# A change to a kernel

A Trainium2 kernel in raw Bass. Each change is traced through the code before it is run; then its result is given, and at the end why.

## The inputs

From the reference program:

~~~python
D_MODEL = 1024
BATCH = 1
SEQ = 256
DEPTH = 1
N_BRANCH = 4
BRANCH_W = D_MODEL // 4
POOL_WINDOWS = (2, 4, 8, 16)
POOL_GROUPS = len(POOL_WINDOWS)
POOL_GW = BRANCH_W // POOL_GROUPS
SG_HEADS = 4
SG_CHUNK = 128
SG_HD = BRANCH_W // SG_HEADS
CONV_WIDTH = 31
ATT_HEADS = 4
ATT_HD = BRANCH_W // ATT_HEADS
ATT_BLOCK = 128
COL_SIZES = (
    BRANCH_W,
    2 * BRANCH_W,
    2 * BRANCH_W,
    BRANCH_W,
    BRANCH_W,
    BRANCH_W,
    ATT_HEADS,
    N_BRANCH * D_MODEL,
)
COL_TOTAL = int(sum(COL_SIZES))
COL_SPLITS = tuple(int(i) for i in np.cumsum(COL_SIZES)[:-1])
N_EXPERTS = 64
TOP_K = 6
N_GROUPS = 8
TOPK_GROUPS = 4
EXPERT_FF = 256
SHARED_FF = 256
ROUTE_SCALE = 2.5
MOE_CHUNK = 128
EPS = 1e-6
N_MOD = 6
kernel_name = "hybrid_pool_sgmlp_conformer_fox_moe_adaln"
_drawn_inputs = setup_inputs
def setup_inputs(seed: int = 0) -> dict:
    key = jax.random.key(seed)
    ks = jax.random.split(key, 32)
    f32 = jnp.float32
    n = lambda i, shape: jax.random.normal(ks[i], shape, dtype=f32)
    L, D, E = DEPTH, D_MODEL, N_EXPERTS
    return {
        "x": n(0, (BATCH, SEQ, D)),
        "c": n(1, (BATCH, D)),
        "w_in": n(2, (L, D, COL_TOTAL)) * D ** -0.5,
        "b_f": 3.0 + 0.5 * n(3, (L, ATT_HEADS)),
        "pool_w": n(4, (L, POOL_GROUPS, POOL_GW, POOL_GW)) * POOL_GW ** -0.5,
        "pool_scale": 1.0 + 0.1 * n(5, (L, BRANCH_W)),
        "sg_ln_g": 1.0 + 0.1 * n(6, (L, BRANCH_W)),
        "sg_ln_b": 0.02 * n(7, (L, BRANCH_W)),
        "sg_w": n(8, (L, SG_HEADS, SG_CHUNK, SG_CHUNK)) * (0.5 * SG_CHUNK ** -0.5),
        "sg_b": 1.0 + 0.1 * n(9, (L, SG_HEADS, SG_CHUNK)),
        "conv_w": n(10, (L, CONV_WIDTH, BRANCH_W)) * CONV_WIDTH ** -0.5,
        "conv_b": 0.02 * n(11, (L, BRANCH_W)),
        "conv_ln_g": 1.0 + 0.1 * n(12, (L, BRANCH_W)),
        "conv_ln_b": 0.02 * n(13, (L, BRANCH_W)),
        "w_branch": n(14, (L, N_BRANCH, BRANCH_W, D)) * BRANCH_W ** -0.5,
        "w_out": n(15, (L, D, D)) * D ** -0.5,
        "mix_norm_g": 1.0 + 0.1 * n(16, (L, D)),
        "ffn_norm_g": 1.0 + 0.1 * n(17, (L, D)),
        "ada_w": n(18, (L, D, N_MOD * D)) * (0.5 * D ** -0.5),
        "ada_b": 0.02 * n(19, (L, N_MOD * D)),
        "router_w": n(20, (L, D, E)) * D ** -0.5,
        "router_bias": 0.01 * n(21, (L, E)),
        "exp_w1": n(22, (L, E, D, EXPERT_FF)) * D ** -0.5,
        "exp_w3": n(23, (L, E, D, EXPERT_FF)) * D ** -0.5,
        "exp_w2": n(24, (L, E, EXPERT_FF, D)) * EXPERT_FF ** -0.5,
        "shared_w1": n(25, (L, D, SHARED_FF)) * D ** -0.5,
        "shared_w3": n(26, (L, D, SHARED_FF)) * D ** -0.5,
        "shared_w2": n(27, (L, SHARED_FF, D)) * SHARED_FF ** -0.5,
        "final_norm_g": 1.0 + 0.1 * n(28, (D,)),
    }
def setup_inputs(seed=0):
    import zlib
    import numpy as np
    out = dict(_drawn_inputs(seed))
    spreads = {}
    factors = {'sg_ln_g': 3.095, 'sg_ln_b': 26.535, 'conv_b': 3.527, 'conv_ln_b': 3.761}
    for name, (base, spread) in spreads.items():
        noise = np.random.default_rng([zlib.crc32(name.encode()), seed]).standard_normal(out[name].shape)
        drawn = base * np.exp(spread * noise) if base else spread * noise
        out[name] = __import__('jax').numpy.asarray(drawn.astype(out[name].dtype))
    for name, factor in factors.items():
        out[name] = (out[name] * factor).astype(out[name].dtype)
    return out
~~~

## The kernel

This version passes the check below. Parts that the changes do not touch are left out, as marked.

~~~python
from contextlib import ExitStack
import concourse.bass as bass
from concourse import mybir
F32 = mybir.dt.float32
I32 = mybir.dt.int32
F32R = mybir.dt.float32r
ALU = mybir.AluOpType
ACT = mybir.ActivationFunctionType
AX = mybir.AxisListType.X
P = 128
D = 1024
T = 256
TB = T // P
KD = D // P
BW = 256
NB = 4
HEADS = 4
HD = BW // HEADS
TAPS = 31
E = 64
# ... lines 21 to 25 left out
CAP = 32
PAIRS = E // 2
MAX_PASS = P // CAP
EPS = 1e-6
NEG = -1e30
COL = {"pool": 0, "sg_u": 256, "sg_v": 512, "conv_a": 768, "conv_g": 1024, "q": 1280, "k": 1536,
       "v": 1792, "f": 2048, "gate": 2052}
RING_PAIRS = 2
SLOTS = 6 * RING_PAIRS
STEPS = PAIRS // RING_PAIRS
GROUP = 4
# ... lines 37 to 42 stand in the diff
CONV_AT = 4
LAG = 3
AHEAD = 2
N_GATE = 16
N_EARLY = 8
ADA_AT = [0, 2, 1, 3, 4, 5, 8, 9, 6, 7, 10, 11]
CONV_FIRST = 15
def unit_plan():
    units = [("ada", i) for i in range(8)] + [("mix", i) for i in range(8)]
    for g in range(N_GATE):
# ... lines 53 to 63 left out
CONST = {"ident": 128, "upper": 128, "strict": 128, "ones": 256,
         "fold": 64, "inv": 512, "iota": CAP, "thr": 3, "mask": 384}
C_AT, C_W = {}, 0
for _n, _w in CONST.items():
    C_AT[_n] = C_W
    C_W += _w
C_EARLY = C_AT["upper"]
PARAM = {"c": 8, "mix_g": 8, "shift_b": 8, "scale_b": 8, "pool_scale": 2, "conv_b": 2, "conv_g": 2, "conv_beta": 2,
         "conv_w": 2 * TAPS, "b_f": 1}
P_AT, P_W = {}, 0
for _n, _w in PARAM.items():
    P_AT[_n] = P_W
    P_W += _w
MISC = {"wf": KD * HEADS, "sg_w": HEADS * P, "pool_w": 2 * P, "sg_g": BW, "sg_beta": BW, "sg_bias": 2 * T}
# ... lines 78 to 82 left out
def decoder_layer(nc, a, out):
    with ExitStack() as ctx:
        def sb(name, shape, dt=F32):
            return ctx.enter_context(nc.sbuf_tensor(name, shape, dt))
        def sem(name):
            return ctx.enter_context(nc.semaphore(name))
# ... lines 89 to 98 left out
                    return flat
                names = "abcd"[:len(shape)]
                pattern = "p (" + " ".join(names) + ") -> p " + " ".join(names)
                return flat.rearrange(pattern, **{x: d for x, d in zip(names, shape)})
            return carve
        ring = sb("ring", [P, SLOTS, UNIT])
# ... lines 105 to 129 stand in the diff
        wsum = sb("wsum", [P, TB])
        most = sb("most", [P, 3])
        over = sb("over", [P, 3])
        n_pass = sb("n_pass", [P, 1], I32)
        top8 = sb("top8", [P, TB, 8])
        def mi(name, pattern, **kw):
            return misc[:, M_AT[name]:M_AT[name] + MISC[name]].rearrange(pattern, **kw)
        wf = mi("wf", "p (k h) -> p k h", h=HEADS)
        sgw = mi("sg_w", "p (h t) -> p h t", h=HEADS)
# ... lines 139 to 145 left out
        reg2 = h2_hT[:, 0:2 * D]
        part = reg2[:, :].rearrange("p (i n) -> p i n", i=4)
        scale_b = reg2[:, 0:D]
        probT = reg2[:, 0:HEADS * 384].rearrange("p (h t) -> p h t", h=HEADS)
        h2 = reg2[:, :].rearrange("p (b d) -> p b d", b=TB)
        reg3 = sb("reg3", [P, 2 * D])
        c3 = carver(reg3, 2 * D)
        zv, tv, zu, tu = c3(TB, BW), c3(TB, BW), c3(2, T), c3(2, T)
        gate_m, scale_f = reg3[:, 0:D], reg3[:, D:2 * D]
        final_g = scale_f
        reg4 = sb("reg4", [P, 2 * D])
        prob = reg4[:, 0:HEADS * 384].rearrange("p (h t) -> p h t", h=HEADS)
        gate_f, shift_f = reg4[:, 0:D], reg4[:, D:2 * D]
        with ExitStack() as mixing:
            def early(name, shape):
                return mixing.enter_context(nc.sbuf_tensor(name, shape, F32))
            reg1 = early("reg1", [P, 2 * D])
            xn = reg1[:, :].rearrange("p (b d) -> p b d", b=TB)
            qa = reg1[0:KA, 0:D].rearrange("p (h t) -> p h t", h=HEADS)
            ka = reg1[0:KA, D:2 * D].rearrange("p (h t) -> p h t", h=HEADS)
            merged = reg1[:, :].rearrange("p (k t) -> p k t", k=KD)
            W5 = 5 * (PP + T)
            reg5 = early("reg5", [P, W5])
            junk = reg5[:, 0:D]
            c5 = carver(reg5, W5)
            w2s, w4s, w8s = c5(2, PP + T), c5(2, PP + T), c5(PP + T)
            W6 = 8284
# ... lines 173 to 179 stand in the diff
            sig_c = c6(2, T)
            mean_c, rs_c = sig_c[:, 0, :], sig_c[:, 1, :]
# ... lines 182 to 197 stand in the diff
            return xg[:, k // 2, k % 2 * GROUP + m, :] if parity else xg[:, m, k % 2 * GROUP + k // 2, :]
# ... lines 199 to 204 stand in the diff
        score, sel, gt, eq = cr(TB, E), cr(TB, E), cr(TB, E), cr(TB, E)
        pre, picked, pos, gates = cr(TB, E), cr(TB, E), cr(TB, E), cr(TB, E)
        cm = carver(gate_m, D)
        top = cm(TB, GROUPS, 8)
        gs, gt_g, eq_g, pre_g = (cm(TB, GROUPS) for _ in range(4))
        hidT_s = cm(TB, 2, P)
        ch = carver(shift_f, D)
        sg1, th, hid = ch(FF), ch(FF), ch(FF)
        bank = [ctx.enter_context(nc.psum_tensor(f"bank{i}", [P, 512], F32)) for i in range(8)]
        B_UNIT = [0, 1]
        B_CAST = [3, 3, 3, 3, 3, 3, 3, 2]
        B_OUT = [0, 1, 2, 3]
        B_GATH, B_HID, B_Y = 4, 5, [6, 7]
        B_FIRST = [6, 3]
        B_SCORE = [0, 1]
# ... lines 220 to 225 stand in the diff
        names = """x_in const_in par_in misc_in late_in bias_in v_step a_step p_step
            final_in c_sig c_rep x_sq x_var x_rstd xn_done xT_done ada_done ada_read col_done acc_step ac_done h_done
            unit_done f_done f_read exp_f cum_done cum_rows  conv_done
            q_done k_done tv_done sigv_done v_var v_rstd vn_done tu_done sigu_done
            sgw_done sg_done sg_y pooled_done pool_mm pool_y zero_done
            csum_done conv_c cvar_done conv_var conv_rstd conv_n conv_sig conv_y
            logits_done logit_done exp_done prob_done pT_done pT_read av_done av_y
            gb_done merged_done branch_done acc_done cast_done cast_read out_mm
            x2_done x2_sq x2_var x2_rstd h2_done h2T_done h2T_read
            part_done rest_done sc_half sc_read sc_mm score_done picked_done rank_done npass_done sh_done sh_sig sh_hid sh_T sh_TT sw2_in
            take_built pair_gates gate_mm slot_gated gathered gath_read first_read sig1_done th_done hid_done turn_done turn_read
            sw2_gated give_read y0_done y_gated y_top y_split pos_next sum_done x3_sq x3_var x3_rstd fin_done stored""".split()
        S = {n: sem(n) for n in names}
        unit_read = [sem(f"unit_read{b}") for b in range(2)]
        def cn(name, lo=0, hi=None):
            at = C_AT[name]
            return const[:, at + lo:at + (CONST[name] if hi is None else hi)]
        def pr(name, lo=0, hi=None):
            at = P_AT[name]
            return par[:, at + lo:at + (PARAM[name] if hi is None else hi)]
# ... lines 246 to 250 left out
            def link(ins):
                count[0] += 1
                ins.then_inc(s, 1)
                eng.wait_ge(s, count[0])
            return link
        def source(u):
# ... lines 257 to 260 left out
            if kind in ("mix", "gate"):
                c = COL[MIX[i]] if kind == "mix" else COL["gate"] + (i % 4) * D + (i // 4) * 256
# ... lines 263 to 268 left out
        def used_up(u):
            kind, i = u
            return {"ada": (S["ada_done"], i + 1) if i < N_EARLY else (S["acc_done"], i - N_EARLY + 1), "mix": (S["unit_done"], i + 1), "gate": (S["unit_done"], 9 + i),
                    "branch": (S["branch_done"], 4 * i + 4), "out": (S["out_mm"], 4), "sw1": (S["sh_done"], TB),
                    "sw3": (S["sh_done"], TB)}[kind]
        w13_src = [a[n][0].rearrange("e (p k) f -> e p (k f)", k=KD) for n in ("exp_w1", "exp_w3")]
# ... lines 275 to 277 left out
        def _(sp):
            sp.dma_start(x_sb[:, :, :], a["x"][0].rearrange("(b p) d -> p b d", p=P)).then_inc(S["x_in"], 16)
            for u in UNITS:
                if u in BEFORE:
                    sp.wait_ge(*used_up(BEFORE[u]))
# ... lines 283 to 286 left out
                sp.dma_start(dst, src).then_inc(landed[SLOT[u]], 16)
            def load_13(r, e, w, it):
                sp.dma_start(ring[:, 6 * r + 2 * e + w, :],
                             w13_src[w][bass.ds(it * (2 * RING_PAIRS) + (2 * r + e), 1)].rearrange("e p n -> (e p) n"))\
                  .then_inc(w13_landed[r], 16)
            def load_2(r, e, it):
# ... lines 293 to 302 stand in the diff
                    for e in range(2):
                        load_2(r, e, it)
            for r in range(RING_PAIRS):
                for e in range(2):
# ... lines 307 to 316 stand in the diff
            with sp.Fori(STEPS - 1, passes * STEPS) as use:
# ... lines 318 to 324 stand in the diff
        @block.gpsimd
        def _(pool):
            link = linker(pool, S["p_step"])
            link(pool.memset(glu[:, :, 0:PAD], 0.0))
            def fill(t, value, count):
# ... lines 330 to 334 left out
            pool.dma_start(const[:, C_EARLY:], a["const"][:, C_EARLY:]).then_inc(S["misc_in"], 16)
# ... lines 336 to 345 left out
            pool.dma_start(shared_w2, a["shared_w2"][0].rearrange("(p j) d -> p (j d)", j=2)).then_inc(S["sw2_in"], 16)
            pool.wait_ge(S["pT_done"], HEADS)
            pool.wait_ge(S["av_done"], 1)
            for dst, v in ((gate_m, 2), (scale_b, 4), (shift_f, 3), (gate_f, 5)):
                pool.dma_start(dst, a["ada_bp"][0:1, v * D:(v + 1) * D].partition_broadcast(P)).then_inc(S["bias_in"], 16)
# ... lines 351 to 355 left out
        def _(act):
            link = linker(act, S["a_step"])
            act.dma_start(par[:, :], a["par"]).then_inc(S["par_in"], 16)
            act.dma_start(const[:, 0:C_EARLY], a["const"][:, 0:C_EARLY]).then_inc(S["const_in"], 16)
            act.wait_ge(S["par_in"], 16)
            act.activation(csig[:, :], pr("c"), ACT.Sigmoid).then_inc(S["c_sig"], 1)
            act.wait_ge(S["x_in"], 16)
            for tb in range(TB):
                link(act.activation(junk[:, :], x_sb[:, tb, :], ACT.Square, accum_out=ssq[:, tb:tb + 1]))
            act.activation(ssq[:, 2:4], ssq[:, 0:2], ACT.Copy, scale=1.0 / D).then_inc(S["x_sq"], 1)
            act.wait_ge(S["x_var"], 1)
            act.activation(rstd[:, 2:4], rstd[:, 0:2], ACT.Sqrt).then_inc(S["x_rstd"], 1)
            for i in range(4):
                act.wait_ge(S["ada_done"], 2 * i + 2)
                act.activation(part[:, i, :], bank[i][:, :], ACT.Copy).then_inc(S["ada_read"], 1)
                if i % 2:
                    act.wait_ge(S["xT_done"], 2 * KD)
                    act.wait_ge(S["ac_done"], i + 1)
                    for k in (2 * i, 2 * i + 1):
                        act.activation(hT[:, k, :], bank[4 + k // 2][:, (k % 2) * 256:(k % 2 + 1) * 256], ACT.Identity,
                                       bias=s_c[:, k:k + 1], scale=a_c[:, k:k + 1]).then_inc(S["h_done"], 1)
# ... lines 377 to 385 left out
            for h in range(HEADS):
                lo = 64 * (h % 2)
                ins = act.activation(qa[0:HD, h, :], ub(2)[lo:lo + HD, (h // 2) * T:(h // 2 + 1) * T], ACT.Copy,
                                     scale=HD ** -0.5)
                ins.then_inc(unit_read[0] if h == HEADS - 1 else S["q_done"], 1)
            act.wait_ge(S["f_read"], 2)
            link(act.activation(fz[:, 2, :], fz[:, 1, :], ACT.Exp, scale=-1.0))
            act.activation(fz[:, 1, :], fz[:, 2, :], ACT.Ln, bias=1.0).then_inc(S["exp_f"], 1)
            read_unit(3)
            for h in range(HEADS):
                lo = 64 * (h % 2)
                ins = act.activation(ka[0:HD, h, :], ub(3)[lo:lo + HD, (h // 2) * T:(h // 2 + 1) * T], ACT.Copy)
                ins.then_inc(unit_read[1] if h == HEADS - 1 else S["k_done"], 1)
# ... lines 399 to 404 left out
            def exps(h):
                act.wait_ge(S["logit_done"], 3 * (h + 1))
                for qb in range(2):
                    lo, n = (0, P) if qb == 0 else (P, T)
                    act.activation(prob[:, h, lo:lo + n], logit[:, h % 2, lo:lo + n], ACT.Exp,
                                   bias=nmax[:, h, qb:qb + 1], accum_out=psum_p[:, h, qb:qb + 1])\
# ... lines 411 to 436 left out
            act.activation(rstd[:, 14:16], rstd[:, 12:14], ACT.Sqrt).then_inc(S["v_rstd"], 1)
            act.wait_ge(S["av_done"], 1)
            act.activation(y[:, 3, :, :].rearrange("p j t -> p (j t)"), bank[4][:, :], ACT.Copy).then_inc(S["av_y"], 1)
            for g in range(N_GATE):
# ... lines 441 to 449 left out
            def square_2(k):
                cols = slice((k % 2) * 512, (k % 2 + 1) * 512)
                act.wait_ge(S["x2_done"], k + 1)
                act.activation(sig[:, k % 2, :], x_sb[:, k // 2, cols], ACT.Square, scale=1.0 / 32, accum_out=ssq[:, 4 + k:5 + k])\
                   .then_inc(S["x2_sq"], 1)
            def root_2(tb):
                act.wait_ge(S["x2_var"], tb + 1)
                act.activation(rstd[:, 6 + tb:7 + tb], rstd[:, 4 + tb:5 + tb], ACT.Sqrt).then_inc(S["x2_rstd"], 1)
# ... lines 458 to 463 left out
            def leading(tb):
                act.activation(h_part[0][:, tb, :, :], h2[:, tb, :].rearrange("p (q k) -> p k q", k=KD), ACT.Copy)\
# ... lines 466 to 495 left out
            def body(use):
                for m in range(BODY_PAIRS):
                    n = use * BODY_PAIRS + m
                    r, step = m % 2, use * (BODY_PAIRS // 2) + m // 2
                    def copy_gathered(q):
                        act.wait_ge(S["gathered"], 2 * n + (KD + 1 + q))
                        act.activation(gathered_row(1 - m // GROUP, 2 * (m % GROUP) + q),
                                       bank[B_GATH][:, :].rearrange("p (m s) -> p m s", m=GROUP), ACT.Copy)\
                           .then_inc(S["gath_read"], 1)
                    act.wait_ge(w13_used[r], step + 1)
                    act.activation(sg1[:, :], bank[B_HID][:, 0:FF], ACT.Sigmoid).then_inc(S["sig1_done"], 1)
                    act.wait_ge(S["slot_gated"], 4 * n + 4)
                    act.activation(give[:, r, :], bank[B_Y[0]][:, 0:P], ACT.Copy)\
                       .then_inc(S["give_read"], 1)
                    copy_gathered(0)
                    act.wait_ge(S["turn_done"], n + 1)
                    act.activation(turned[:, r, :, :].rearrange("p k s -> p (k s)"), bank[B_HID][:, 0:2 * P], ACT.Copy)\
                       .then_inc(S["turn_read"], 1)
                    copy_gathered(1)
                    act.wait_ge(S["y_gated"], 2 * n + 1)
                    act.activation(y_part[0][:, 0:512], bank[B_Y[0]][:, :], ACT.Copy).then_inc(S["y_top"], 1)
                    act.wait_ge(S["y_gated"], 2 * n + 2)
                    act.activation(y_part[0][:, 512:D], bank[B_Y[1]][:, :], ACT.Copy).then_inc(S["y_top"], 1)
            with act.Fori(0, SPLIT) as use:
                body(use)
            act.wait_ge(S["sh_T"], 1)
            act.activation(hidT_s[:, :, :, :].rearrange("p b j t -> p (b j t)"), bank[B_GATH][:, :], ACT.Copy)\
               .then_inc(S["sh_TT"], 1)
            act.wait_ge(S["npass_done"], 1)
            passes = act.value_load(n_pass[0:1, 0:1], min_val=1, max_val=MAX_PASS)
# ... lines 526 to 537 stand in the diff
            link = linker(dve, S["v_step"])
            dve.wait_ge(S["c_sig"], 1)
            link(dve.tensor_tensor(cact[:, :], csig[:, :], pr("c"), ALU.mult))
            dve.tensor_copy(crep[:, :, :], cact[:, :].unsqueeze(2).to_broadcast([P, KD, 32])).then_inc(S["c_rep"], 1)
            dve.wait_ge(S["x_sq"], 1)
            link(dve.tensor_scalar(rstd[:, 0:2], ssq[:, 2:4], EPS, None, ALU.add))
            dve.reciprocal(rstd[:, 0:2], rstd[:, 0:2]).then_inc(S["x_var"], 1)
            dve.wait_ge(S["x_rstd"], 1)
            for tb in range(TB):
                dve.tensor_scalar(xn[:, tb, :], x_sb[:, tb, :], rstd[:, 2 + tb:3 + tb], None, ALU.mult)\
                   .then_inc(S["xn_done"], 1)
            for i in range(4):
                dve.wait_ge(S["col_done"], i + 1)
                at = slice(4 * (i // 2), 4 * (i // 2) + 4)
                link(dve.tensor_reduce(ada_c[:, i, :], bank[i][:, :].rearrange("p (c q r) -> p c q r", c=4, q=4)[:, :, :, 0],
                                       AX, ALU.add))
                if i % 2 == 0:
                    dve.tensor_tensor(s_c[:, at], ada_c[:, i, :], pr("shift_b")[:, at], ALU.add).then_inc(S["ac_done"], 1)
                else:
                    link(dve.tensor_tensor(ada_c[:, i, :], ada_c[:, i, :], pr("scale_b")[:, at], ALU.add))
                    dve.scalar_tensor_tensor(out=a_c[:, at], in0=ada_c[:, i, :], scalar=1.0, in1=pr("mix_g")[:, at],
# ... lines 559 to 561 left out
                    for k in (2 * i - 2, 2 * i - 1):
                        dve.tensor_scalar(hT[:, k, :], bank[4 + k // 2][:, (k % 2) * 256:(k % 2 + 1) * 256], a_c[:, k:k + 1],
                                          s_c[:, k:k + 1], ALU.mult, ALU.add).then_inc(S["h_done"], 1)
            dve.wait_ge(S["misc_in"], 32)
            for h in range(HEADS):
# ... lines 567 to 573 left out
            dve.tensor_scalar(fz[:, 0, :], bank[7][0:HEADS, 0:T], par[0:HEADS, P_AT["b_f"]:P_AT["b_f"] + 1], None,
# ... lines 575 to 581 left out
            dve.tensor_tensor_scan(fz[:, 0, :], const[0:HEADS, C_AT["ones"]:C_AT["ones"] + T], fz[:, 2, :], 0.0,
# ... lines 583 to 586 left out
            def conv_taps(first, last):
                for i in range(first, last):
# ... lines 589 to 598 left out
            def accumulate(i):
# ... lines 600 to 606 left out
                for q in range(4):
                    at = cact[:, 4 * half + q:4 * half + q + 1]
# ... lines 609 to 615 left out
                dve.sem_inc(S["acc_done"], 1)
            conv_taps(0, CONV_FIRST)
            def mask_and_max(h):
# ... lines 619 to 624 left out
                for qb in range(2):
                    lo, n = (0, P) if qb == 0 else (P, T)
                    dve.tensor_reduce(nmax[:, h, qb:qb + 1], logit[:, h % 2, lo:lo + n], AX, ALU.max, negate=True)\
                       .then_inc(S["logit_done"], 1)
            def normalise(h):
                dve.wait_ge(S["exp_done"], 2 * (h + 1))
                link(dve.reciprocal(rden[:, h, :], psum_p[:, h, :]))
                for qb in range(2):
                    lo, n = (0, P) if qb == 0 else (P, T)
                    dve.tensor_scalar(prob[:, h, lo:lo + n], prob[:, h, lo:lo + n], rden[:, h, qb:qb + 1], None, ALU.mult)\
# ... lines 635 to 654 left out
            for tb in range(TB):
                link(dve.bn_stats(stats[:, tb, :], zv[:, tb, :]))
                link(dve.bn_aggr(mv[:, tb, :], stats[:, tb, :]))
            link(dve.tensor_scalar(rstd[:, 12:14], mv[:, :, 1], EPS, None, ALU.add))
            dve.reciprocal(rstd[:, 12:14], rstd[:, 12:14]).then_inc(S["v_var"], 1)
# ... lines 660 to 664 left out
            inv = cn("inv").rearrange("p (j t) -> p j t", j=2)
            link(dve.tensor_tensor(pooled[0:64, 0, :], w2s[0:64, 0, PP:], inv[0:64, 0, :], ALU.mult))
            link(dve.tensor_tensor(pooled[64:P, 0, :], w4s[64:P, 0, PP:], inv[64:P, 0, :], ALU.mult))
            link(dve.tensor_tensor(pooled[0:64, 1, :], w8s[0:64, PP:], inv[0:64, 1, :], ALU.mult))
            link(dve.tensor_tensor(pooled[64:P, 1, :], w8s[64:P, PP:], w8s[64:P, PP - 8:PP + T - 8], ALU.add))
            link(dve.tensor_tensor(pooled[64:P, 1, :], pooled[64:P, 1, :], inv[64:P, 1, :], ALU.mult))
            dve.tensor_tensor(pooled[:, :, :], pooled[:, :, :], zp[:, :, PP:], ALU.subtract).then_inc(S["pooled_done"], 1)
            dve.wait_ge(S["v_rstd"], 1)
            for tb in range(TB):
                link(dve.tensor_scalar(zv[:, tb, :], zv[:, tb, :], mv[:, tb, 0:1], rstd[:, 14 + tb:15 + tb],
# ... lines 675 to 693 left out
            def conv_norm_2():
                dve.wait_ge(S["cvar_done"], 1)
                link(dve.tensor_scalar(rs_c[:, :], bank[6][:, 0:T], 1.0 / BW, EPS, ALU.mult, ALU.add))
                dve.reciprocal(rs_c[:, :], rs_c[:, :]).then_inc(S["conv_var"], 1)
            def merge(g):
# ... lines 699 to 702 left out
                o = dst if n == 0 else gb[:, :]
# ... lines 704 to 706 left out
                if n:
                    dve.wait_ge(S["gb_done"], g + 1)
                    dve.tensor_tensor(dst, dst, gb[:, :], ALU.add).then_inc(S["merged_done"], 1)
            def cast_out(m):
                cols = slice((m % 2) * 512, (m % 2 + 1) * 512)
                dst = [gate_m, scale_b, shift_f, gate_f][m // 2][:, cols]
# ... lines 713 to 720 left out
                ins.then_inc(S["cast_read"], 1)
# ... lines 722 to 732 left out
            for g in range(N_GATE):
# ... lines 734 to 736 left out
                if g + AHEAD < N_GATE - 2:
                    accumulate(g + AHEAD)
            accumulate(N_GATE - 2)
            accumulate(N_GATE - 1)
            def residual_2(k):
                tb, cols = k // 2, slice((k % 2) * 512, (k % 2 + 1) * 512)
                dve.wait_ge(S["out_mm"], k + 1)
                if k == 0:
                    dve.wait_ge(S["cast_read"], 6)
                if k:
                    dve.wait_ge(S["x2_done"], k)
                link(dve.tensor_tensor(gb[:, :], bank[OUT_BANK[k]][:, :], gate_m[:, cols], ALU.mult))
                dve.tensor_tensor(x_sb[:, tb, cols], x_sb[:, tb, cols], gb[:, :], ALU.add).then_inc(S["x2_done"], 1)
                dve.wait_ge(S["x2_done"], k + 1)
                link(dve.tensor_tensor(h2[:, tb, cols], x_sb[:, tb, cols], scale_f[:, cols], ALU.mult))
            def norm_2(tb):
                dve.wait_ge(S["x2_sq"], 2 * tb + 2)
                link(dve.tensor_scalar(rstd[:, 4 + tb:5 + tb], ssq[:, 4 + 2 * tb:5 + 2 * tb], ssq[:, 5 + 2 * tb:6 + 2 * tb], EPS,
                                       ALU.add, ALU.add))
                dve.reciprocal(rstd[:, 4 + tb:5 + tb], rstd[:, 4 + tb:5 + tb]).then_inc(S["x2_var"], 1)
                dve.wait_ge(S["x2_rstd"], tb + 1)
                dve.scalar_tensor_tensor(out=h2[:, tb, :], in0=h2[:, tb, :], scalar=rstd[:, 6 + tb:7 + tb],
                                         in1=shift_f[:, :], op0=ALU.mult, op1=ALU.add).then_inc(S["h2_done"], 1)
            def trailing(tb):
                dve.wait_ge(S["part_done"], tb + 1)
                dve.tensor_tensor(h_part[1][:, tb, :, :], h2[:, tb, :].rearrange("p (q k) -> p k q", k=KD),
# ... lines 763 to 812 left out
            def build(m, first, before):
                sl = slice(first, first + 2) if isinstance(first, int) else bass.ds(first, 2)
                if not isinstance(first, int):
# ... lines 816 to 821 left out
            def pair_gates(r, first):
                sl = slice(first, first + 2) if isinstance(first, int) else bass.ds(first, 2)
# ... lines 824 to 845 left out
            for m in range(GROUP, BODY_PAIRS):
# ... lines 847 to 849 left out
            link(dve.reciprocal(wsum[:, :], wsum[:, :]))
            link(dve.tensor_scalar(wsum[:, :], wsum[:, :], ROUTE_SCALE, None, ALU.mult))
            link(dve.tensor_tensor(gates[:, :, 0:E], gt[:, :, :], wsum[:, :].unsqueeze(2).to_broadcast([P, TB, E]), ALU.mult))
            link(dve.tensor_copy(gate_parts[:, :, 0, :], gates[:, :, :]))
            link(dve.tensor_tensor(gate_parts[:, :, 1, :], gates[:, :, :], gate_parts[:, :, 0, :], ALU.subtract))
            for r in range(2):
                link(dve.tensor_copy(turner[:, r, 0:P], ident))
# ... lines 857 to 867 stand in the diff
                    r = m % 2
                    dve.wait_ge(S["sig1_done"], n + 1)
                    dve.tensor_tensor(th[:, :], sg1[:, :], bank[B_HID][:, 0:FF], ALU.mult).then_inc(S["th_done"], 1)
                    dve.wait_ge(S["gate_mm"], n + 1)
                    for tb in range(TB):
                        for e in range(2):
                            q, at = slice(CAP * (2 * tb + e), CAP * (2 * tb + e + 1)), P + 4 * tb + e
                            dve.tensor_reduce(slot_gate[q, r:r + 1], bank[B_Y[0]][q, at:at + 3:2], AX, ALU.add)\
                               .then_inc(S["slot_gated"], 1)
                    dve.wait_ge(S["th_done"], n + 1)
                    dve.wait_ge(S["slot_gated"], 4 * n + 4)
                    dve.scalar_tensor_tensor(out=hid[:, :], in0=th[:, :], scalar=slot_gate[:, r:r + 1],
                                             in1=bank[B_HID][:, FF:2 * FF], op0=ALU.mult, op1=ALU.mult)\
                       .then_inc(S["hid_done"], 1)
                    dve.wait_ge(S["turn_done"], n + 1)
                    first = (use + 1) % BODIES * (2 * BODY_PAIRS) + 2 * m
                    build(m, first, n + BODY_PAIRS)
                    pair_gates(r, use % BODIES * (2 * BODY_PAIRS) + 2 * (m + 2) if m < BODY_PAIRS - 2 else first - 2 * (BODY_PAIRS - 2))
                    for hf in range(2):
                        if hf:
                            dve.wait_ge(w2_used[r], use * (BODY_PAIRS // 2) + m // 2 + 1)
                        else:
# ... lines 890 to 913 stand in the diff
                                             in1=final_g[:, cols], op0=ALU.mult, op1=ALU.mult).then_inc(S["fin_done"], 1)
        @block.tensor
        def _(pe):
            def mm(o, lhsT, rhs, start=True, stop=True):
                return pe.matmul(o, lhsT, rhs, start=start, stop=stop, skip_group_check=True)
# ... lines 919 to 921 left out
            def ada(i):
# ... lines 923 to 925 left out
                for q in range(4):
                    ins = mm(bank[i // 2][32 * q:32 * q + 32, :], crep[:, 4 * (i % 2) + q, :], w[:, q, :], i % 2 == 0, i % 2 == 1)
# ... lines 928 to 981 left out
            for k in range(KD):
                ins = mm(bank[7][0:HEADS, 0:T], wf[:, k, :], hT[:, k, :], k == 0, k == KD - 1)
# ... lines 984 to 989 left out
            for h in range(HEADS):
# ... lines 991 to 998 left out
            def attend():
                pe.wait_ge(unit_read[0], 3)
                for h in range(HEADS):
                    pe.wait_ge(S["pT_read"], HEADS if h == 0 else h + 1)
# ... lines 1003 to 1008 left out
            def spatial():
                pe.wait_ge(S["vn_done"], TB)
                pe.wait_ge(S["sgw_done"], HEADS)
                for h in range(HEADS):
# ... lines 1013 to 1026 left out
            def cast(m):
                pe.wait_ge(S["acc_done"], 2 * m + 2)
                if m:
                    pe.wait_ge(S["cast_read"], min(m, 6))
# ... lines 1031 to 1047 left out
            for g in range(N_GATE):
# ... lines 1049 to 1065 left out
            for g in range(N_GATE - LAG, N_GATE):
                branch(g)
            cast(6)
            def turn_h2(tb):
                pe.wait_ge(S["h2_done"], tb + 1)
                for q in range(2):
                    for k in range(4):
                        ins = pe.transpose(bank[OUT_BANK[2 * tb + q]][:, k * P:(k + 1) * P],
                                           h2[:, tb, 4 * q + k::KD], ident)
# ... lines 1075 to 1077 left out
            for k in range(4):
                tb, hf = k // 2, k % 2
# ... lines 1080 to 1082 left out
                if k == 2:
                    pe.wait_ge(S["gb_done"], N_GATE)
                if k == 3:
                    turn_h2(0)
                for j in range(KD):
                    pe.wait_ge(S["merged_done"], 3 * (j // 2 + 1))
                    w = unit(("out", j // 2))
                    ins = mm(bank[OUT_BANK[k]][:, :], merged[:, j, tb * P:(tb + 1) * P],
                             w[:, (j % 2) * D + hf * 512:(j % 2) * D + (hf + 1) * 512], j == 0, j == KD - 1)
# ... lines 1092 to 1109 left out
            def shared_hidden(tb, first, last):
                for k in range(first, last):
                    ins = mm(bank[B_SHARED[tb]][:, :].rearrange("p (w f) -> p w f", w=2), hT[:, k, tb * P:(tb + 1) * P],
                             sw13[:, :, k, :], k == 0, k == KD - 1)
                if last == KD:
# ... lines 1115 to 1148 left out
            def scatter(b, hf, start=False, stop=False):
                for i in range(2):
                    for tb in range(TB):
                        side = slice(2 * CAP * tb, 2 * CAP * (tb + 1))
                        ins = mm(bank[B_OUT[2 * tb + hf]][:, :], give[side, b, :], y_part[i][side, hf * 512:(hf + 1) * 512],
                                 start and i == 0, stop and i == 1)
                return ins
            def body(use):
                for m in range(BODY_PAIRS):
                    n = use * BODY_PAIRS + m
                    first = isinstance(use, int) and n == 0
                    opening = isinstance(use, int) and n == 1
# ... lines 1161 to 1173 stand in the diff
                    pe.wait_ge(S["pair_gates"], n + 1)
                    mm(bank[B_Y[0]][:, 0:P + 8], take[:, parity, gm, :, :], turner[:, r, :]).then_inc(S["gate_mm"], 1)
                    if gm == 0:
                        pe.wait_ge(S["take_built"], 2 * n + 4 * GROUP)
                    if first:
                        pe.wait_ge(S["sh_hid"], TB)
                    gather(1 - parity, 2 * gm)
                    if opening:
                        pe.wait_ge(S["cast_read"], 8)
                    if not first:
                        scatter(1 - r, 0, opening)
                        scatter(1 - r, 1, opening)
                    pe.wait_ge(S["hid_done"], n + 1)
                    for j in range(2):
                        ins = pe.transpose(bank[B_HID][:, j * P:(j + 1) * P], hid[:, j::2], ident)
                    ins.then_inc(S["turn_done"], 1)
                    pe.wait_ge(S["gath_read"], 2 * n + (KD // 2 + 1))
                    gather(1 - parity, 2 * gm + 1)
                    pe.wait_ge(S["turn_read"], n + 1)
                    pe.wait_ge(S["give_read"], n + 1)
                    pe.wait_ge(w2_landed[r], (step + 1) * 32)
                    for hf in range(2):
                        for j in range(2):
                            for q in range(4):
                                side = slice(CAP * q, CAP * (q + 1))
# ... lines 1199 to 1206 stand in the diff
                for j in range(2):
                    ins = pe.transpose(bank[B_GATH][:, (2 * tb + j) * P:(2 * tb + j + 1) * P], hid_s[:, tb, j::2], ident)
            ins.then_inc(S["sh_T"], 1)
            for k in range(4):
                tb, hf = k // 2, k % 2
                mm(bank[B_OUT[k]][:, :], ident, x_sb[:, tb, hf * 512:(hf + 1) * 512], False, False)
            pe.wait_ge(S["sw2_gated"], 2)
            pe.wait_ge(S["sh_TT"], 1)
            for k in range(4):
                tb, hf = k // 2, k % 2
# ... lines 1217 to 1228 stand in the diff
    import numpy as np
    c = {n: np.zeros((P, w), np.float32) for n, w in CONST.items()}
    i, j = np.arange(P)[:, None], np.arange(P)[None, :]
    c["ident"][:] = i == j
    c["upper"][:] = i <= j
    c["strict"][:] = i < j
# ... lines 1235 to 1239 left out
    for g in range(4):
        c["inv"][64 * (g % 2):64 * (g % 2) + 64, (g // 2) * T:(g // 2 + 1) * T] = 1.0 / np.minimum(t, 2 ** (g + 1))
# ... lines 1242 to 1245 left out
def lay_out(inp):
# ... lines 1247 to 1252 left out
    b_f[0:HEADS, 0] = inp["b_f"][0]
    par = np.concatenate(cols + [b_f], 1)
    wf = inp["w_in"][0][:, COL["f"]:COL["f"] + HEADS].reshape(KD, P, HEADS).transpose(1, 0, 2).reshape(P, KD * HEADS)
    sg_w = inp["sg_w"][0].transpose(2, 0, 1).reshape(P, HEADS * P)
# ... lines 1257 to 1264 left out
    return par, misc, np.ascontiguousarray(inp["ada_b"])
_INS = ["x", "w_in", "w_branch", "w_out", "ffn_norm_g", "ada_w", "router_w", "router_bias", "exp_w1", "exp_w3", "exp_w2",
        "shared_w1", "shared_w3", "shared_w2", "final_norm_g"]
def kernel(**inputs):
# ... lines 1269 to 1275 left out
    arrays["par"], arrays["misc"], arrays["ada_bp"] = lay_out(small)
    arrays["const"] = constants()
# ... lines 1278 to 1280 left out
    out = nc.dram_tensor("out_dram", (1, T, D), F32, kind="ExternalOutput").ap()
# ... lines 1282 to 1284 left out
~~~

## The check

Each version is built for the chip and then run in the instruction-level simulator with its race detector on. The run must end, and the outputs must be finite and agree with the reference within bounds. A version can fail by a data race, a semaphore race, a deadlock, NaN or inf, wrong values, a read of memory that it has not written, or a refusal by the build. The simulator fills memory that was never written with NaN and refuses most reads of bytes that still belong to an earlier tile. The race detector takes semaphore waits and drains, with what follows from them, as order. Queue order serves between TensorE's matmuls and transposes, except in the row-tile case below; on another engine it does not order a compute instruction's write after an earlier compute instruction's read, whatever the distance. It also counts as data races, when nothing orders them, two engines on one PSUM bank and 32-partition quadrant, reads included; two matmuls from different row tiles of one tiling mode into one bank and quadrant; and two Pool instructions in which different Q7 cores both read or both write the same 16 partitions, the cores being counted from each operand's start partition. A wait on an engine's compute instruction covers its earlier compute instructions. Most reads of SBUF or PSUM bytes last written under another tensor's name are refused, padding included.

## Change 1, to the kernel above

~~~diff
--- before.py
+++ after.py
@@ -37,6 +37,7 @@
 BODY_PAIRS = 2 * GROUP
 BODIES = PAIRS // BODY_PAIRS
 SPLIT = BODIES // 2
+SPARE_PAIR = BODY_PAIRS - 1
 SPAN = GROUP * P
 UNIT = 2048
 MIX = ["conv_g", "conv_a", "q", "k", "v", "sg_v", "sg_u", "pool"]
@@ -105,25 +106,15 @@
         const_misc = sb("const_misc", [P, C_W + M_W])
         const, misc = const_misc[:, 0:C_W], const_misc[:, C_W:C_W + M_W]
         shared_w2 = const_misc[:, C_W + M_W - UNIT:]
-        par = sb("par", [P, P_W])
         x_sb = sb("x_sb", [P, TB, D])
         h2_hT = sb("h2_hT", [P, 4 * D])
         hT = h2_hT[:, 2 * D:].rearrange("p (k t) -> p k t", k=KD)
         xg = h2_hT[:, :].rearrange("p (m k s) -> p m k s", m=GROUP, k=KD)
         router = sb("router", [P, KD, E])
         r_bias = sb("r_bias", [P, E])
-        crep = sb("crep", [P, KD, 32])
-        csig = sb("csig", [P, KD])
-        cact = sb("cact", [P, KD])
         part2 = sb("part2", [P, 2, 512])
-        ada_c = sb("ada_c", [P, 4, 4])
-        a_c = sb("a_c", [P, KD])
-        s_c = sb("s_c", [P, KD])
         ssq = sb("ssq", [P, 8])
         rstd = sb("rstd", [P, 16])
-        nmax = sb("nmax", [P, HEADS, 2])
-        psum_p = sb("psum_p", [P, HEADS, 2])
-        rden = sb("rden", [P, HEADS, 2])
         stats = sb("stats", [P, TB, 6])
         mv = sb("mv", [P, TB, 2])
         need = sb("need", [P, TB])
@@ -173,7 +164,6 @@
             reg6 = early("reg6", [P, W6])
             c6 = carver(reg6, W6)
             y = c6(NB, 2, T)
-            gb = c6(2 * T)
             glu = c6(2, PAD + T)
             conv = c6(2, T)
             sq_c = c6(2, T)
@@ -182,16 +172,27 @@
             zp = c6(2, PP + T)
             pooled = c6(2, T)
             sig = c6(LAG + 2, 2 * T)
+            gb = c6(2 * T)
             logit = sig[:, 0:2, 0:384]
             v_sb = sig[:, 2, :].rearrange("p (b c) -> p b c", b=TB)
+            par = early("par", [P, P_W])
+            crep = early("crep", [P, KD, 32])
+            csig = early("csig", [P, KD])
+            cact = early("cact", [P, KD])
+            ada_c = early("ada_c", [P, 4, 4])
+            a_c = early("a_c", [P, KD])
+            s_c = early("s_c", [P, KD])
+            nmax = early("nmax", [P, HEADS, 2])
+            psum_p = early("psum_p", [P, HEADS, 2])
+            rden = early("rden", [P, HEADS, 2])
             fz = sig[0:HEADS, 3:5, :].rearrange("p a t -> p (a t)")[:, 0:3 * T].rearrange("p (r t) -> p r t", r=3)
+        y_part = [sb(f"y_part{i}", [P, D], F32R) for i in range(2)]
         take = sb("take", [P, 2, GROUP, TB, 2 * CAP], F32R)
         give = sb("give", [P, 2, P], F32R)
         gate_parts = sb("gate_parts", [P, TB, 2, E], F32R)
         turner = sb("turner", [P, 2, P + 8], F32R)
-        turned = sb("turned", [P, 2, 2, P])
+        turned = const[:, C_AT["inv"]:C_AT["inv"] + 4 * P].rearrange("p (r j s) -> p r j s", r=2, j=2)
         h_part = [sb(f"h_part{i}", [P, TB, KD, P], F32R) for i in range(2)]
-        y_part = [sb(f"y_part{i}", [P, D], F32R) for i in range(2)]
         hid_s = router[:, :, :].rearrange("p k e -> p (k e)").rearrange("p (t f) -> p t f", t=TB)
         sc_T = turned[:, 0, :, :]
         def gathered_at(parity, m, k):
@@ -199,6 +200,7 @@
         def gathered_row(parity, k):
             return xg[:, k // 2, k % 2 * GROUP:(k % 2 + 1) * GROUP, :] if parity else xg[:, :, k % 2 * GROUP + k // 2, :]
         slot_gate = sb("slot_gate", [P, 2])
+        spare = sb("spare", [P, 2, UNIT])
         gb2 = part2[:, 0, :]
         flat2 = part2[:, :, :].rearrange("p m n -> p (m n)")
         cr = carver(flat2, 2 * 512)
@@ -220,6 +222,7 @@
         B_SHARED = [7, 4]
         landed = [sem(f"landed{s}") for s in range(SLOTS)]
         w13_landed = [sem(f"w13_landed{r}") for r in range(RING_PAIRS)]
+        spare_landed = sem("spare_landed")
         w2_landed = [sem(f"w2_landed{r}") for r in range(RING_PAIRS)]
         w13_used = [sem(f"w13_used{r}") for r in range(RING_PAIRS)]
         w2_used = [sem(f"w2_used{r}") for r in range(RING_PAIRS)]
@@ -293,10 +296,10 @@
                 sp.dma_start(ring[:, 6 * r + 4 + e, :],
                              w2_src[bass.ds(it * (2 * RING_PAIRS) + (2 * r + e), 1)].rearrange("e p n -> (e p) n"))\
                   .then_inc(w2_landed[r], 16)
-            def load_step(use, it):
+            def load_step(use, it, spared=False):
                 for r in range(RING_PAIRS):
                     sp.wait_ge(w13_used[r], use)
-                    for e in range(2):
+                    for e in range(spared and r == SPARE_PAIR % 2, 2):
                         for w in range(2):
                             load_13(r, e, w, it)
                     sp.wait_ge(w2_used[r], use)
@@ -307,10 +310,19 @@
                     for w in range(2):
                         sp.wait_ge(*used_up(LAST[6 * r + 2 * e + w]))
                         load_13(r, e, w, 0)
+                if r:
+                    sp.wait_ge(S["acc_done"], N_GATE)
+                    sp.wait_ge(S["x2_done"], 4)
+                    sp.wait_ge(S["x2_sq"], 4)
+                    for w in range(2):
+                        sp.dma_start(spare[:, w, :], w13_src[w][2 * SPARE_PAIR]).then_inc(spare_landed, 16)
                 for e in range(2):
                     sp.wait_ge(*used_up(LAST[6 * r + 4 + e]))
                     load_2(r, e, 0)
-            with sp.Fori(1, STEPS - 1) as it:
+            with sp.Fori(1, SPARE_PAIR // 2) as it:
+                load_step(it, it)
+            load_step(SPARE_PAIR // 2, SPARE_PAIR // 2, True)
+            with sp.Fori(SPARE_PAIR // 2 + 1, STEPS - 1) as it:
                 load_step(it, it)
             sp.wait_ge(S["npass_done"], 1)
             passes = sp.value_load(n_pass[0:1, 0:1], min_val=1, max_val=MAX_PASS)
@@ -318,7 +330,7 @@
                 load_step(use, use % STEPS)
             for k in range(4):
                 sp.wait_ge(S["fin_done"], k + 1)
-                tb, hf = k // 2, k % 2
+                tb, hf = 1 - k // 2, k % 2
                 sp.dma_start(out[0, tb * P:(tb + 1) * P, hf * 512:(hf + 1) * 512],
                              h2[:, tb, hf * 512:(hf + 1) * 512]).then_inc(S["stored"], 16)
             sp.wait_ge(S["stored"], 64)
@@ -526,12 +538,12 @@
             with act.Fori(SPLIT, passes * BODIES) as use:
                 body(use)
             act.activation(rstd[:, 4:5], rstd[:, 5:6], ACT.Sqrt).then_inc(S["a_step"], 1)
-            for tb in range(TB):
-                for hf in range(2):
-                    act.wait_ge(S["sum_done"], hf + 1)
-                    act.activation(h2[:, tb, hf * 512:(hf + 1) * 512], bank[B_OUT[2 * tb + hf]][:, :], ACT.Square, scale=1.0 / 32,
-                                   accum_out=ssq[:, 2 * tb + hf:2 * tb + hf + 1]).then_inc(S["x3_sq"], 1)
-                act.wait_ge(S["x3_var"], tb + 1)
+            for hf in range(2):
+                act.wait_ge(S["sum_done"], hf + 1)
+                act.activation(h2[:, 0, hf * 512:(hf + 1) * 512], bank[B_OUT[hf]][:, :], ACT.Square, scale=1.0 / 32,
+                               accum_out=ssq[:, hf:hf + 1]).then_inc(S["x3_sq"], 1)
+            for tb in (1, 0):
+                act.wait_ge(S["x3_var"], 2 - tb)
                 act.activation(rstd[:, 10 + tb:11 + tb], rstd[:, 8 + tb:9 + tb], ACT.Sqrt).then_inc(S["x3_rstd"], 1)
         @block.vector
         def _(dve):
@@ -857,11 +869,6 @@
                 pair_gates(r, 2 * r)
             shared_product(1)
             cast_out(7)
-            dve.wait_ge(S["cast_read"], 8)
-            dve.wait_ge(S["sw2_in"], 16)
-            for j in range(2):
-                dve.tensor_tensor(shared_w2[:, j * D:(j + 1) * D], shared_w2[:, j * D:(j + 1) * D], gate_f, ALU.mult)\
-                   .then_inc(S["sw2_gated"], 1)
             def body(use):
                 for m in range(BODY_PAIRS):
                     n = use * BODY_PAIRS + m
@@ -890,24 +897,37 @@
                             dve.wait_ge(S["y0_done"], n + 1)
                         dve.tensor_tensor(bank[B_Y[hf]][:, :], bank[B_Y[hf]][:, :], gate_f[:, hf * 512:(hf + 1) * 512], ALU.mult)\
                            .then_inc(S["y_gated"], 1)
-                    for hf in range(2):
                         cols = slice(hf * 512, (hf + 1) * 512)
                         dve.wait_ge(S["y_top"], 2 * n + (hf + 1))
                         dve.tensor_tensor(y_part[1][:, cols], bank[B_Y[hf]][:, :], y_part[0][:, cols], ALU.subtract)\
                            .then_inc(S["y_split"], 1)
-            with dve.Fori(0, SPLIT) as use:
+            with dve.Fori(0, 1) as use:
+                body(use)
+            dve.wait_ge(S["cast_read"], 8)
+            dve.wait_ge(S["sw2_in"], 16)
+            for j in range(2):
+                dve.tensor_tensor(shared_w2[:, j * D:(j + 1) * D], shared_w2[:, j * D:(j + 1) * D], gate_f, ALU.mult)\
+                   .then_inc(S["sw2_gated"], 1)
+            with dve.Fori(1, SPLIT) as use:
                 body(use)
             dve.wait_ge(S["npass_done"], 1)
             passes = dve.value_load(n_pass[0:1, 0:1], min_val=1, max_val=MAX_PASS)
             with dve.Fori(SPLIT, passes * BODIES) as use:
                 body(use)
             dve.wait_ge(S["final_in"], 16)
-            for tb in range(TB):
-                dve.wait_ge(S["x3_sq"], 2 * tb + 2)
-                link(dve.tensor_scalar(rstd[:, 8 + tb:9 + tb], ssq[:, 2 * tb:1 + 2 * tb], ssq[:, 1 + 2 * tb:2 + 2 * tb], EPS,
-                                       ALU.add, ALU.add))
-                dve.reciprocal(rstd[:, 8 + tb:9 + tb], rstd[:, 8 + tb:9 + tb]).then_inc(S["x3_var"], 1)
-                dve.wait_ge(S["x3_rstd"], tb + 1)
+            for hf in range(2):
+                dve.wait_ge(S["sum_done"], hf + 1)
+                link(dve.bn_stats(stats[:, hf, :], bank[B_OUT[2 + hf]][:, :]))
+            link(dve.bn_aggr(mv[:, 0, :], stats[:, :, :]))
+            link(dve.scalar_tensor_tensor(out=rstd[:, 9:10], in0=mv[:, 0, 0:1], scalar=mv[:, 0, 0:1], in1=mv[:, 0, 1:2],
+                                          op0=ALU.mult, op1=ALU.add))
+            link(dve.tensor_scalar(rstd[:, 9:10], rstd[:, 9:10], EPS, None, ALU.add))
+            dve.reciprocal(rstd[:, 9:10], rstd[:, 9:10]).then_inc(S["x3_var"], 1)
+            dve.wait_ge(S["x3_sq"], 2)
+            link(dve.tensor_scalar(rstd[:, 8:9], ssq[:, 0:1], ssq[:, 1:2], EPS, ALU.add, ALU.add))
+            dve.reciprocal(rstd[:, 8:9], rstd[:, 8:9]).then_inc(S["x3_var"], 1)
+            for tb in (1, 0):
+                dve.wait_ge(S["x3_rstd"], 2 - tb)
                 for hf in range(2):
                     cols = slice(hf * 512, (hf + 1) * 512)
                     dve.scalar_tensor_tensor(out=h2[:, tb, cols], in0=bank[B_OUT[2 * tb + hf]][:, :], scalar=rstd[:, 10 + tb:11 + tb],
@@ -1161,13 +1181,18 @@
                     r, gm, parity = m % 2, m % GROUP, m // GROUP
                     step = use * (BODY_PAIRS // 2) + m // 2
                     pe.wait_ge(S["gath_read"], 2 * n + KD // 2)
-                    pe.wait_ge(w13_landed[r], (step + 1) * 64)
+                    spared = isinstance(use, int) and n == SPARE_PAIR
+                    late = r == SPARE_PAIR % 2 and not (isinstance(use, int) and n < SPARE_PAIR)
+                    if spared:
+                        pe.wait_ge(spare_landed, 32)
+                    pe.wait_ge(w13_landed[r], step * 64 + (32 if late else 64))
                     w13 = ring[:, 6 * r:6 * r + 4, :].rearrange("p (e w) (k f) -> p e w k f", e=2, k=KD)
                     for k in range(KD):
                         for q in range(4):
                             side = slice(CAP * q, CAP * (q + 1))
+                            w_k = spare_w[:, :, k, :] if spared and q % 2 == 0 else w13[:, q % 2, :, k, :]
                             ins = mm(bank[B_HID][side, :].rearrange("p (w f) -> p w f", w=2),
-                                     gathered_at(parity, gm, k)[:, side], w13[:, q % 2, :, k, :], k == 0, k == KD - 1)
+                                     gathered_at(parity, gm, k)[:, side], w_k, k == 0, k == KD - 1)
                     ins.then_inc(w13_used[r], 1)
                     if not first:
                         pe.wait_ge(S["y_split"], 2 * n)
@@ -1199,8 +1224,8 @@
                                 ins = mm(bank[B_Y[hf]][side, :], turned[:, r, j, side],
                                          ring[:, 6 * r + 4 + q % 2, j * D + hf * 512:j * D + (hf + 1) * 512], j == 0, j == 1)
                         ins.then_inc(w2_used[r] if hf else S["y0_done"], 1)
-            body(0)
-            with pe.Fori(1, SPLIT) as use:
+            spare_w = spare[:, :, :].rearrange("p w (k f) -> p w k f", k=KD)
+            for use in range(SPLIT):
                 body(use)
             pe.wait_ge(S["gath_read"], 2 * BODY_PAIRS * SPLIT + KD // 2)
             for tb in range(TB):
@@ -1217,12 +1242,14 @@
                 for j in range(2):
                     mm(bank[B_OUT[k]][:, :], hidT_s[:, tb, j, :],
                        shared_w2[:, j * D + hf * 512:j * D + (hf + 1) * 512], False, False)
+            for use in range(SPLIT, BODIES - 1):
+                body(use)
             passes = pe.value_load(n_pass[0:1, 0:1], min_val=1, max_val=MAX_PASS)
-            with pe.Fori(SPLIT, passes * BODIES) as use:
+            with pe.Fori(BODIES - 1, passes * BODIES) as use:
                 body(use)
             last = passes * (2 * PAIRS)
+            pe.wait_ge(S["give_read"], passes * PAIRS)
             pe.wait_ge(S["y_split"], last)
-            pe.wait_ge(S["give_read"], passes * PAIRS)
             for hf in range(2):
                 scatter(1, hf, stop=True).then_inc(S["sum_done"], 1)
 def constants():
~~~

### Trace

1. Diff in order.
   - `SPARE_PAIR = 7`.
   - `par`, `crep`, `csig`, `cact`, `ada_c`, `a_c`, `s_c`, `nmax`, `psum_p`, `rden` become `early` tensors behind `reg6`.
   - `gb` moves to the end of `reg6`.
   - `y_part` moves to the front of the late tensors, and `turned` becomes a view of the `inv` columns of `const`.
   - New tensor `spare` [128, 2, 2048] and new semaphore `spare_landed`.
   - SP: a `spared` load step, the spare loads, a split Fori, and stores in the order tb 1, 0.
   - ACT: final squares for tb 0 only, roots in the order 1, 0.
   - DVE: the shared_w2 gating moves behind body 0, the two `hf` loops merge, and tb 1's statistics use bn_stats on banks 2 and 3.
   - PE: spare operands and new wait values, bodies 0 to 2 unrolled, two tail waits swapped.

2. Space, in fp32 words per partition. The moved small tensors hold 103+256+8+8+16+8+8+8+8+8 = 431. The early phase is reg1 2048 + reg5 1360 + reg6 8284 + 431 = 12123 (W6 forces PP+PAD = 46, so PP is 16 with PAD 30). The late phase is y_part 2048, take 1024, give 256, gate_parts 256, turner 272, h_part 4096, slot_gate 2, spare 4096 = 12050. The peak is what it was, because the 431 words only changed place.

3. Overlaps, as offsets in reg6. gate_parts lies at -80..176, turner at 176..448, h_part at 448..4544, slot_gate at 4544, spare at 4552..8648. reg6 holds y 0..2048, glu ..2620, conv ..3132, sq_c ..3644, sig_c ..4156, zp ..4700, pooled ..5212, sig ..7772, gb ..8284. h_part therefore meets y, glu, conv, sq_c, sig_c and zp. Does `leading(0)` overwrite any of them in use? It follows h2, which follows `out_mm`, which follows the merge of every branch, so PE's reads of `y` are done. gb, still live in residuals 2 and 3, no longer lies under h_part.

4. Spare lies over zp, pooled, sig, gb, all of par and all of crep. Can its DMA strike a live reader? SP waits `acc_done` 16, `x2_done` 4 and `x2_sq` 4. The last gb read is the instruction that raises `x2_done` to 4, and square_2's last write of `sig` raises `x2_sq` to 4. PE's crep reads precede `out_mm`, which DVE waited for. cact, which `accumulate` reads, lies past spare's end. A later use of sig in left-out lines cannot be seen; no printed line has one.

5. y_part lies over reg1, hence over `merged`. Its first write is ACT's copy after `y_gated` 1, long after all `out_mm`. take and give lie over reg5, whose windows are consumed before pooling finishes.

6. `turned`: inv starts at 128*3+256+64 = 704 and spans 512, exactly turned's 2*2*128. C_W is 1635 and M_W is 1824, so shared_w2 starts at 3459-2048 = 1411 and does not touch 704..1216. The inv reads are the printed pooling products on DVE, ahead of `pooled_done`; turned is filled by the routing and the bodies. The tensor name is the same and the dtype is F32 as before.

7. Spare load counts. Expert index at it=3, r=1, e=0 is 3*4+2 = 14 = `2 * SPARE_PAIR`. `range(True, 2)` gives e=1 only. w13_landed[1] after steps 0, 1, 2 is 64, 128, 192, and after step 3 it is 224. PE at n=1, 3, 5 waits 64, 128, 192; at n=7 it waits 3*64+32 = 224. At use=1, m=1, step 4 it waits 288 = 224+64, and in the dynamic loop `late` stays true. r=0 keeps 64 per step. Every wait equals the sum of all DMAs issued, so partial increments cannot meet it.

8. `spare_w[:, :, k, :]` is [P, w, f], as is `w13[:, q % 2, :, k, :]`, and q%2==0 is e=0. The stale ring slots of e=0 are not read at n=7. `spare_landed` 32 is both DMAs. At it=4, SP waits w13_used[1] >= 4, which pair 7 supplies.

9. Can SP's new wait hang? All UNITS are issued before it, and x2 depends on those, on casts and on other queues' DMAs. The expert loads behind it are needed only by the bodies. The Fori ranges 1..2, 3, 4..14, 15.. cover every step.

10. The removed `cast_read` 8 wait before body 0: body 0 reads `gate_f`, whose second half `cast_out(7)` wrote. Is that read-after-write open? The body first does `dve.wait_ge(S["th_done"], n + 1)` on DVE's own later instruction, and a wait covers earlier ones, so it closes. PE still holds its first scatter for `cast_read` 8. A write of `th` after a read by `shared_product(1)` would need left-out lines; nothing printed shows it reading `th`. ACT's `sg1` write at n=0 never had that cover either.

11. Gating after body 0: `sw2_gated` reaches 2 before DVE enters use 1. PE asks for it only after two bodies, and DVE's gating asks nothing of PE, so no cycle arises.

12. Merged loop, n=0: DVE waits y0_done 1, gates bank 6, waits y_top 1. ACT copies bank 6 on y_gated 1, without needing 2. DVE splits bank 6, waits w2_used, gates bank 7, waits y_top 2. PE raises w2_used without waiting for y_gated. Bank 6 is rewritten only after `y_split` 2n, which follows y_top, so ACT is clear too. y_part is rewritten after PE's transposes, which come after its scatter. The middle trip n=9 shifts the counts alike: 19 and 20.

13. PE unrolling: `first` and `opening` depend on n and hold only at n=0 and 1. The uses run 0, 1, shared work, 2, then Fori from 3 to passes*4. The value_load of n_pass is later than before. Swapping the give_read and y_split waits changes nothing.

14. Final norm. sum_done 1 means banks 0 and 2 are complete, sum_done 2 banks 1 and 3. ACT squares banks 0 and 1; DVE's bn_stats takes banks 2 and 3, 512 columns each, so no bank is shared. Two equal-sized chunks aggregate to mean and variance, and mean*mean+var is the mean square. The rstd steps are linked. x3_var 1 belongs to tb 1 and 2 to tb 0; ACT waits `2 - tb`, and DVE mirrors it with x3_rstd.

15. h2[:, 0] is scratch for ACT's squares and then DVE's output; `x3_sq` 2 orders them. h2[:, 1] lies over xg, whose last ACT copies precede the final y_top, covered through y_split and sum_done. SP stores tb 1 first, matching fin_done.

16. Forecast: no failure is found. The riskiest new access is the spare DMA over gb, sig, par and crep; `x2_done` 4 with `x2_sq` 4 closes it. The remaining doubt is left-out uses of moved buffers. A pass is expected.

Verdict before the run: it passes the check (chance of passing: 82 in 100).

### Result

The version passed the check. It also gave the right result on a Trainium2 chip.

## Why change 1 passed

A near version read memory that it had not written, or went out of bounds:

~~~text
RuntimeError: Attempt to read data for sbuf tensor reg1 (id: 25) accessed memory that's potentially conflicting with
  - h_part0 (line 87, 
~~~

From that version to this one:

~~~diff
--- before.py
+++ after.py
@@ -165,5 +165,4 @@
             c6 = carver(reg6, W6)
             y = c6(NB, 2, T)
-            gb = c6(2 * T)
             glu = c6(2, PAD + T)
             conv = c6(2, T)
@@ -174,4 +173,5 @@
             pooled = c6(2, T)
             sig = c6(LAG + 2, 2 * T)
+            gb = c6(2 * T)
             logit = sig[:, 0:2, 0:384]
             v_sb = sig[:, 2, :].rearrange("p (b c) -> p b c", b=TB)
@@ -187,4 +187,5 @@
             rden = early("rden", [P, HEADS, 2])
             fz = sig[0:HEADS, 3:5, :].rearrange("p a t -> p (a t)")[:, 0:3 * T].rearrange("p (r t) -> p r t", r=3)
+        y_part = [sb(f"y_part{i}", [P, D], F32R) for i in range(2)]
         take = sb("take", [P, 2, GROUP, TB, 2 * CAP], F32R)
         give = sb("give", [P, 2, P], F32R)
@@ -193,5 +194,4 @@
         turned = const[:, C_AT["inv"]:C_AT["inv"] + 4 * P].rearrange("p (r j s) -> p r j s", r=2, j=2)
         h_part = [sb(f"h_part{i}", [P, TB, KD, P], F32R) for i in range(2)]
-        y_part = [sb(f"y_part{i}", [P, D], F32R) for i in range(2)]
         hid_s = router[:, :, :].rearrange("p k e -> p (k e)").rearrange("p (t f) -> p t f", t=TB)
         sc_T = turned[:, 0, :, :]
@@ -1186,5 +1186,5 @@
                     if spared:
                         pe.wait_ge(spare_landed, 32)
-                    pe.wait_ge(w13_landed[r], (step + 1) * 64 - (32 if late else 0))
+                    pe.wait_ge(w13_landed[r], step * 64 + (32 if late else 64))
                     w13 = ring[:, 6 * r:6 * r + 4, :].rearrange("p (e w) (k f) -> p e w k f", e=2, k=KD)
                     for k in range(KD):
@@ -1248,7 +1248,8 @@
             with pe.Fori(BODIES - 1, passes * BODIES) as use:
                 body(use)
+            last = passes * (2 * PAIRS)
             pe.wait_ge(S["give_read"], passes * PAIRS)
+            pe.wait_ge(S["y_split"], last)
             for hf in range(2):
-                pe.wait_ge(S["y_split"], passes * (2 * PAIRS) - 1 + hf)
                 scatter(1, hf, stop=True).then_inc(S["sum_done"], 1)
 def constants():
~~~

The easiest place to break was `turned`. As a tensor of its own it took 512 words ahead of `h_part`, so `h_part0` began at word 1024+256+256+272+512 = 2320, clear of `reg1` (0 to 2048). As a view of `const` it takes none. With `y_part` still behind `h_part`, `h_part0` begins at 1808 and lies over the last 240 words of `reg1`, inside block j=7 of `merged`.

PE still reads `merged` after h2 of block 0 is ready: `if k == 3:` calls `turn_h2(0)` before that k's matmuls, and `leading(tb)` fills `h_part[0]` from h2. The near version's message names exactly this pair, a read of `reg1` conflicting with `h_part0`. The reading instruction is cut off; likely it is one of the late `merged` matmuls. The deciding rule is the check's: most reads of bytes last written under another name are refused.

Here `y_part = [sb(f"y_part{i}", [P, D], F32R) for i in range(2)]` stands first and fills 0 to 2048, exactly `reg1`. Its first write, ACT's copy in the body, waits for `y_gated`, long after the last `merged` matmul. `h_part0` moves to 3856, over `reg6`. The chip run of this version is reported right; no chip run of the near version is shown.

The trace in hindsight. The forecast was right. Steps 3 and 5 decided it: `h_part` at 448..4544 of `reg6`, which is 3856 to 7952 overall, and `y_part` over `merged` but written after all `out_mm`. The trace did not name `h_part0` against `reg1` as the hazard; its offsets rule it out. Recounted and right: 431, 12123 and 12050 words, the spare over all of `crep`, 224 and 288 for `w13_landed`, 1411 for `shared_w2`, and 19 and 20 at n=9. Steps 4 and 10 rested partly on left-out lines, for later uses of `sig` and for `shared_product(1)`; the pass shows no fault from them in the runs made.

To carry over. When a buffer is removed from a stack of late tensors that reuse freed space, recompute the start of every tensor behind it, and check which early tensor it now covers and whether that one's last read precedes the first write.
